# A change to a kernel

A Trainium2 kernel in raw Bass. Each change is traced through the code before it is run; then its result is given, and at the end why.

## The inputs

From the reference program:

~~~python
D_MODEL = 1024
BATCH = 1
SEQ = 512
DEPTH = 2
N_MIXERS = 2
HEAD_DIM = 64
A_Q_HEADS = 12
A_KV_HEADS = 4
A_GROUP = A_Q_HEADS // A_KV_HEADS
WINDOW = 128
BLOCK = 128
SPAN = BLOCK + 2 * WINDOW
B_HEADS = 12
GRID_W = 64
NB_ROWS_MAX = 8
NB_COLS = 16
MEM_HEADS = 4
MEM_LEN = 256
N_BUCKETS = 32
MAX_DISTANCE = 128
D_FF = -(-8 * D_MODEL // (3 * 256)) * 256
RMS_EPS = 1e-6
A_IN = (A_Q_HEADS + 2 * A_KV_HEADS + MEM_HEADS) * HEAD_DIM
B_IN = (3 * B_HEADS + MEM_HEADS) * HEAD_DIM
MIX_WIDTH = (A_Q_HEADS + MEM_HEADS) * HEAD_DIM
NEG = -1e30
DEPTH_2 = 1
CHUNK = 64
RWKV_HEAD_DIM = 64
RWKV_WIDTH = D_MODEL
RWKV_HEADS = RWKV_WIDTH // RWKV_HEAD_DIM
CONV_WIDTH = D_MODEL
CONV_KERNEL = 31
DECAY_LORA = D_MODEL // 16
A_LORA = D_MODEL // 16
V_LORA = D_MODEL // 32
G_LORA = D_MODEL // 8
D_FF_2 = -(-8 * D_MODEL // (3 * 256)) * 256
N_IN_COLS = 3 * RWKV_WIDTH + 2 * CONV_WIDTH + 2 * D_MODEL
LN_EPS = 1e-5
GN_EPS = 64e-5
_drawn_inputs = setup_inputs
def setup_inputs(seed=0):
    out = dict(first_inputs(seed))
    for name, value in second_inputs(seed + 1).items():
        if name != "x":
            out[name + "_2"] = value
    return out
def setup_inputs(seed=0):
    import zlib
    import numpy as np
    out = dict(_drawn_inputs(seed))
    spreads = {}
    factors = {'sink_a': 8.0,
     'post_ffn_norm_2': 3.04,
     'decay_w1_2': 3.373,
     'decay_w2_2': 3.676,
     'gn_w_2': 4.063,
     'gn_b_2': 48.262,
     'conv_b_2': 8.0,
     'conv_ln_b_2': 36.916,
     'conv_ln_w_2': 5.798}
    for name, (base, spread) in spreads.items():
        noise = np.random.default_rng([zlib.crc32(name.encode()), seed]).standard_normal(out[name].shape)
        drawn = base * np.exp(spread * noise) if base else spread * noise
        out[name] = __import__('jax').numpy.asarray(drawn.astype(out[name].dtype))
    for name, factor in factors.items():
        out[name] = (out[name] * factor).astype(out[name].dtype)
    return out
~~~

## The kernel

This version passes the check below. Parts that the changes do not touch are left out, as marked.

~~~python
import numpy as np
import concourse.bass as bass
from concourse import mybir
from contextlib import ExitStack
P = 128
D = 1024
KD = D // P
TOK = 512
NT = TOK // P
HD = 64
HEADS = 12
MEM = 256
# ... lines 13 to 15 left out
RH = D // HD
C = 64
NC = TOK // C
# ... lines 19 to 28 left out
GRID_R, GRID_C = 8, 64
VECS = ["norm_mem", "norm_mem", "norm_mix_pre", "norm_mix_pre", "norm_mix_post", "norm_mix_post",
        "norm_ffn_pre", "norm_ffn_pre", "norm_ffn_post", "norm_ffn_post",
        "pre_mix_norm_2", "post_mix_norm_2", "pre_ffn_norm_2", "post_ffn_norm_2",
        "decay_w0_2", "a_0_2",
        "mu_rkv_2", "mu_rkv_2", "mu_rkv_2", "mu_wag_2", "mu_wag_2", "mu_wag_2",
        "k_k_2", "k_a_2", "r_k_2", "gn_w_2", "gn_b_2", "conv_b_2", "conv_ln_w_2", "conv_ln_b_2"]
V0 = {}
for _i, _n in enumerate(VECS):
# ... lines 38 to 44 stand in the diff
    c["ident"] = np.eye(P, dtype=np.float32)
    half = np.arange(P) // HD
    c["head_ones"] = (half[:, None] == half[None, :]).astype(np.float32)
    rel = np.arange(-255, 257)
    n = -rel
    half, exact = 16, 8
    far = np.maximum(np.abs(n), 1).astype(np.float32)
# ... lines 52 to 66 left out
                ck = 16 * g - 8 + j
                if not start <= ck < start + 16:
                    m[q, ty, j, :] = NEG
    c["grid_mask"] = m.reshape(P, 3 * 256)
    i = np.arange(C)
    levels = []
    for z in (1, 2, 4, 8, 16, 32):
# ... lines 74 to 80 stand in the diff
    p = np.arange(P)
    mm[:, M_CENTER:M_BLOCKS] = (np.eye(P) - (p[:, None] // HD == p[None, :] // HD) / HD).reshape(P, 2, C)
    mm[:, M_BLOCKS, 0:NB] = p[:, None] % C // BS == np.arange(NB)[None, :]
    mm[:, M_BLOCKS, BS:2 * BS] = p[:, None] % BS == np.arange(BS)[None, :]
    c["chunk_masks"] = mm
    r = np.ones((P, TOK), np.float32)
    r[:, ::C] = 0.0
    c["chunk_starts"] = r
    return c
CONST_SHAPES = {k: v.shape for k, v in constants().items()}
# ... lines 91 to 97 left out
def build(nc, t, out, scratch):
# ... lines 99 to 102 left out
    with ctx:
# ... lines 104 to 110 left out
        def at(name, shape, offset, dt=f32):
            return nc.alloc_sbuf_tensor_at(name, shape, dt, offset=offset)
        def take(name, shape, dt=f32):
            n = 4 * int(np.prod(shape[1:]))
            o = cursor[0]
            cursor[0] = o + (n + 31) // 32 * 32
            return at(name, shape, o, dt)
        ident = take("ident", [P, P])
        head_ones = take("head_ones", [P, P])
        masks = take("masks", [P, N_MASKS, C])
# ... lines 121 to 131 left out
        decay_end = take("decay_end", [P, KD, NC])
# ... lines 133 to 151 left out
        h_off = cursor[0]
        h_hi = take("h_hi", [P, KD, TOK], f32r)
        h_lo = take("h_lo", [P, KD, TOK], f32r)
        h_sq = at("h_sq", [P, KD, TOK], h_off + 16384)
        h_out = at("h_out", [P, KD, TOK], h_off)
        big = cursor[0]
        unit = 16384
        hid_hi = at("hid_hi", [P, KF, TOK], big, f32r)
        hid_lo = at("hid_lo", [P, KF, TOK], big + KF * 2048, f32r)
        ffo = big + 2 * KF * 2048
        silu = at("silu", [P, 2, TOK], ffo)
        hid = at("hid", [P, 2, TOK], ffo + 4096)
        qT = at("qT", [P, 6, TOK], big)
        kT = at("kT", [P, 6, TOK], big + 12288)
        qmT = at("qmT", [P, 2, TOK], big + 24576)
        vtok = at("vtok", [P, 5, HEADS * HD], big + 28672)
        bias_a = at("bias_a", [P, HEADS, SPAN_A], big + 44032)
        bias_b = at("bias_b", [P, HEADS, 3, SPAN_B], big + 44032)
        so = big + 44032 + 36864
        score = at("score", [P, SCORE_BUFFERS, 388], so)
        pT = at("pT", [P, PT_BUFFERS, SPAN_A], so + SCORE_BUFFERS * 1552)
        o_raw = [at(f"o_raw{i}", [P, TOK], h_off + 16384 * i + 7 * 2048) for i in range(2)]
        rpb_raw = at("rpb_raw", [P, HEADS, 8, 32], so)
        mix_out = at("mix_out", [P, KD, TOK], big)
        mix_sq = at("mix_sq", [P, KD, TOK], big + unit)
        pre_sq = at("pre_sq", [P, KD, TOK], big + 2 * unit)
# ... lines 178 to 182 left out
        x_in = at("x_in", [P, NT, D], big)
        mem_in = at("mem_in", [P, 2, D], big + unit)
        vec_rows = at("vec_rows", [P, 4, P], big + unit + 8192)
        memT = at("memT", [P, KD, MEM], big + 2 * unit)
        mem_sq = at("mem_sq", [P, KD, MEM], big + 2 * unit + 8192)
        mem_hi = [at("mem_hi0", [P, KD, MEM], big + 57344, f32r), at("mem_hi1", [P, KD, MEM], big + 49152, f32r)]
        mem_lo = [at("mem_lo0", [P, KD, MEM], big + 65536, f32r), at("mem_lo1", [P, KD, MEM], big + unit, f32r)]
        u_rkk = at("u_rkk", [P, 2, KD, TOK], big)
        u_r, u_kk = u_rkk[:, 0, :, :], u_rkk[:, 1, :, :]
        v_first, u_w, u_k, u_b = (at(f"u_{n}", [P, KD, TOK], big + (i + 2) * unit) for i, n in enumerate(("v0", "w", "k", "b")))
        c_hi = at("c_hi", [P, KD, TOK], big + 3 * unit, f32r)
        c_lo = at("c_lo", [P, KD, TOK], big + 2 * unit, f32r)
        u_cum = at("u_cum", [P, KD, TOK], h_off)
        u_v = at("u_v", [P, KD, TOK], h_off + unit)
        x_hi = at("x_hi", [P, KD, TOK], big, f32r)
        x_lo = at("x_lo", [P, KD, TOK], big + unit, f32r)
        m_hi = at("m_hi", [P, KD, TOK], big, f32r)
        m_lo = at("m_lo", [P, KD, TOK], big + 2 * unit, f32r)
        ro = big + 6 * unit
        wk = {}
        for n, shape, o in (("mrbk", [P, 2, 2, RH, C], h_off), ("lak", [P, RH, C], big + 2 * unit),
                            ("tri", [P, RH, C], big + 2 * unit + 4096), ("z", [P, 2, 8, C], big + 2 * unit + 8192),
                            ("xx", [P, 2, 8, C], big + 2 * unit + 12288), ("lab", [P, 4, RH, C], raw_off),
                            ("bk", [P, 2, RH, C], x_off), ("triT", [P, 2, 8, C], x_off + 8192),
                            ("triT_last", [P, 2, 8, C], x_off + 12288), ("inv", [P, 4, RH, BS], x_off + 16384),
                            ("rows", [P, BS, 2, BS], x_off + 20480),
                            ("cols0", [P, BS, 2, RH], x_off + 12288), ("cols1", [P, BS, 2, RH], x_off + 22528),
                            ("uv", [P, 2, 2, RH, C], big + 3 * unit)):
            wk[n] = at("wk_" + n, shape, o)
        step_of = [at("step_of0", [P, 2 * C], x_off + 12288), at("step_of1", [P, 2 * C], x_off + 22528)]
        state = at("state", [P, KD, HD], x_off + 24576)
        sel = at("sel", [P, 2, 32], big + 98304)
        pick = [at("pick0", [P, 8, HD], big + 98304 + 768, f32r), at("pick1", [P, 8, HD], o_mem + 4096, f32r)]
        rows_hi = at("rows_hi", [P, TOK], x_off + 26624, f32r)
        rows_lo = at("rows_lo", [P, TOK], spread_off, f32r)
        rk_rows = at("rk_rows", [P, TOK], spread_off)
        y_rows = at("y_rows", [P, TOK], x_off + 20480)
        kk_hi = at("kk_hi", [P, TOK], x_off + 2112 * 8, f32r)
        kk_lo = at("kk_lo", [P, TOK], x_off + 2112 * 9, f32r)
        tmp = [at(f"tmp{i}", [P, NC, C + 1], x_off + 2112 * i) for i in range(10)]
# ... lines 223 to 226 left out
        gate_t = [u_b[:, i, :] for i in range(2)]
        z_t = [z_stage[:, i, :] for i in range(2)]
        lora_t = [u_b[:, 4 + i, :] for i in range(4)]
        end = max(ro, ffo + 8192, so + 12288 + 3072 + 2048, big + 98304 + 768 + 2048)
        assert end <= nc.sbuf_usable_end, (end, nc.sbuf_usable_end)
        ps = ctx.enter_context(nc.psum_tensor("ps", [P, 8, 512], f32))
# ... lines 233 to 329 left out
        def units(layer):
            lst = []
            for tile in range(8):
                for blk in range(NT):
                    for e in range(2):
                        u = {"tile": tile, "e": e, "blk": blk, "sink": None, "bias": None}
                        rows = slice(HD * e, HD * e + HD)
# ... lines 337 to 433 left out
            return 4 * (h & 1) + 2 * (h >> 3) + (h >> 1 & 1)
        def halves_of(kind, *key):
            return [(kind, key + (half,)) for half in range(2)]
        def inverse(j, l):
            (za, zb), (ta, tb) = halves_of("z", j, l), halves_of("turn", j, l - 1)
            return [za, ta, zb, tb]
        products = []
# ... lines 441 to 447 stand in the diff
            else:
                x0, u0, ys0, x1, u1, ys1 = [(k, i) for i in (2 * j - 2, 2 * j - 1) for k in ("x", "u", "ys")]
                products += [x0] + first + [u0] + pairs0 + middle + [ys0] + last + [x1] + pairs1 + [u1]
                products += end + [("v", j)]
                products += [ys1]
                products += [("sums", j - 2)] if j >= 2 else []
                products += [("bT", j), ("lv", j), ("kT", j)]
        x0, u0, ys0, x1, u1, ys1 = [(k, i) for i in (NC - 2, NC - 1) for k in ("x", "u", "ys")]
# ... lines 456 to 462 left out
        def parts_of(product):
            if product[0] in ("pairs", "z", "turn", "tri", "triT", "x", "sums") or product == ("ys", NC - 1):
# ... lines 465 to 475 left out
        bank_out = [sg[f"bank_out{i}"] for i in range(8)]
        def bank_clear(eng, bank):
            eng.wait_ge(bank_out[bank], outs[bank])
        def side(block):
            return slice(64 * block, 64 * block + 64)
        def written(eng, product, part=0):
            eng.wait_ge(sg["product_done"], done_at[product, part])
        def half_out(eng, kind, i, part=0):
            m = product_at[(kind, i)]
            if part in parts_of((kind, i)):
                eng.wait_ge(bank_out[2 * slot_of(m) + part], out_at[(kind, i), part])
        def product_out(eng, kind, i):
            half_out(eng, kind, i, 0)
            half_out(eng, kind, i, 1)
        def block_inverse(eng, link, batch):
            rows = wk["rows"]
            for k in range(1, BS - 1):
                n = BS - 1 - k
                shape = [P, n, 2, k]
                step = step_of[batch][:, 0:2 * n * k].rearrange("p (i q j) -> p i q j", q=2, j=k)
                below = rows[:, k + 1:, :, 0:k]
                link(eng.tensor_tensor(step, rows[:, k + 1:, :, k:k + 1].broadcast_to(shape),
                                       rows[:, k:k + 1, :, 0:k].broadcast_to(shape), ALU.mult))
# ... lines 499 to 502 left out
        def spread_blocks(eng, j):
            shape = [P, RH, NB, BS]
            return eng.tensor_tensor(wk["tri"][:, :, :].rearrange("p h (q n) -> p h q n", n=BS),
                                     wk["inv"][:, j, :, :].unsqueeze(2).broadcast_to(shape),
                                     masks[:, M_BLOCKS, 0:NB].unsqueeze(1).unsqueeze(3).broadcast_to(shape), ALU.mult)
        vec_loads = []
        i = 0
        while i < len(VECS):
# ... lines 511 to 514 left out
            else:
                a = t[name] if len(t[name].shape) == 2 else t[name][0]
# ... lines 517 to 531 left out
        out_s = at("out_s", [P, NT, D], big)
# ... lines 533 to 538 left out
        def cols_of(half):
            return slice(HALF * half, HALF * half + HALF)
# ... lines 541 to 586 left out
        def scale_by_decay(dve, k):
# ... lines 588 to 592 left out
            nc.vector.tensor_tensor(u_r[:, c, :], u_r[:, c, :], d, ALU.mult)
            dve.wait_ge(sg["b_ready"], HEAD_ORDER.index(c) + 1)
            nc.vector.tensor_tensor(kk[:, :, 1:C], kk[:, :, 1:C], by_chunk[:, :, 0:C - 1], ALU.mult)
            nc.vector.scalar_tensor_tensor(u_b[:, c, :], u_b[:, c, :], -1.0, inv, ALU.mult, ALU.mult).then_inc(sg["b_tilde"], 1)
            nc.vector.tensor_tensor(u_k[:, c, :], u_k[:, c, :], inv, ALU.mult).then_inc(sg["k_tilde"], 1)
        @block.sync
        def _(sp):
            rp = scratch["rpb_rows"]
            n_rpb = rp.shape[1]
            window = HEADS * 8 * 31
            for p, pan in enumerate(panels):
# ... lines 604 to 609 left out
                if p == 4:
                    sp.dma_start(x_in[:, :, :], t["x"][0].rearrange("(n p) d -> p n d", p=P)).then_inc(sg["x_loaded"], 16)
                    for name, dst in (("head_ones", head_ones[:, :]), ("chunk_masks", masks[:, :, :])):
# ... lines 613 to 622 left out
                        sp.wait_ge(sg[f"cum_out{i}"], 16)
                    for c in range(0, CUM_STAGES, 2):
                        sp.dma_start(u_cum[:, c:c + 2, :], scratch["cum"][:, c:c + 2, :]).then_inc(sg[f"merge_in{c // 2}"], 16)
                    sp.wait_ge(sg["v_out"], 16)
                    sp.dma_start(u_v[:, :, :], scratch["v"]).then_inc(sg["v_back"], 16)
                if p == L["rwkv_out"].p0 + 2:
                    written(sp, ("z", (NC // 2 - 1, LEVELS[1], 1)))
# ... lines 630 to 636 stand in the diff
                    product_out(sp, "x", NC - 1)
                    for c in range(KD):
                        sp.dma_start(u_kk[:, c, :], scratch["z"][c]).then_inc(sg[f"merge_in{c // 2}"], 16)
                    product_out(sp, "ys", NC - 1)
                    for c in range(KD):
                        sp.dma_start(u_w[:, c, :], scratch["z"][KD + c]).then_inc(sg[f"merge_in{c // 2}"], 16)
                    sp.dma_start(x_res[:, :, :], scratch["x"]).then_inc(sg["x_in_again"], 16)
# ... lines 644 to 647 left out
                if p == L["q0"].p0 + 4:
                    sp.wait_ge(sg["tvec_ready"], 1)
                    sp.dma_start(scratch["tvec"], tvec_s[:, None, :].broadcast_to([HEADS, 16, 512])
# ... lines 651 to 704 left out
        def _(pool):
# ... lines 706 to 804 left out
            def b_of(m):
# ... lines 806 to 808 left out
                nc.gpsimd.tensor_tensor(u_b[:, c, :], u_b[:, c, :], u_kk[:, c, :], ALU.mult).then_inc(sg["b_ready"], 1)
# ... lines 810 to 833 left out
            for j in range(NC // 2):
                product_out(pool, "lab", j)
                if j < 2:
                    pool.wait_ge(sg["blocks_read"], 1)
                for e in range(2):
                    w = wk["lab"][:, j, 8 * e:8 * e + 8, :]
                    nc.gpsimd.tensor_tensor(w, w, masks[:, M_EYE:M_EYE + 1, :].broadcast_to([P, 8, C]), ALU.add
                                            ).then_inc(sg["lab_eye"], 1)
            for j in range(1, NC // 2):
# ... lines 843 to 848 left out
            for c in range(KD):
                if c % 2 == 0:
                    product_out(pool, "bonus", c // 2)
# ... lines 852 to 854 left out
            for c in range(1, KD):
                pool.wait_ge(sg["y_scaled"], c + 1)
                nc.gpsimd.tensor_tensor(u_r[:, c, :], u_r[:, c, :], u_v[:, c, :], ALU.add).then_inc(sg["y_bonus"], 1)
            for c in range(KD):
# ... lines 859 to 861 left out
                nc.gpsimd.tensor_tensor(u_b[:, c, :], u_b[:, c, :], u_w[:, c, :], ALU.mult).then_inc(sg["conv_gated"], 1)
# ... lines 863 to 865 left out
            add_residual_in_halves("out2", u_b)
# ... lines 867 to 874 left out
        def _(act):
# ... lines 876 to 972 left out
            def joint_in_halves(name, dst, sq, gain, after):
# ... lines 974 to 1025 left out
                for c in range(4, KD):
                    square_of(c, slice(0, TOK))
# ... lines 1028 to 1209 left out
            for i, b in groups("rkv"):
                which, c = RKV_ORDER[i // KD], i % KD
                nc.scalar.activation((u_r, u_k, v_first)[which][:, c, :], ps[:, b, :], ACT.Copy,
# ... lines 1213 to 1220 left out
            def a_of(c):
                act.wait_ge(sg["pre_a"], c + 1)
                nc.scalar.activation(u_b[:, c, :], ps[:, 7, :], ACT.Sigmoid, bias=vec("a_0_2", c)
                                     ).then_inc(sg["a_ready"], 1)
            def kk_square(m):
# ... lines 1226 to 1231 left out
                nc.scalar.activation(tmp_flat[SQUARES[m]], u_k[:, c, :], ACT.Square, scale=vec("k_k_2", c)
# ... lines 1233 to 1236 left out
            def mix_of(m):
# ... lines 1238 to 1245 left out
                nc.scalar.activation(ps[:, MIX_BANKS[2 * m % 3], :], u_b[:, c, :], ACT.Identity, scale=vec("k_a_2", c),
# ... lines 1247 to 1251 left out
                nc.scalar.activation(ps[:, MIX_BANKS[(2 * m + 1) % 3], :], u_r[:, c, :], ACT.Copy, scale=vec("r_k_2", c)
# ... lines 1253 to 1324 left out
            for m, (kind, i) in enumerate(products):
                slot = slot_of(m)
                for part in parts_of((kind, i)):
# ... lines 1328 to 1330 left out
                    if kind == "ys" and part == 0:
                        written(act, product)
                        nc.scalar.activation(u_k[:, :, i * C:(i + 1) * C], src, ACT.Square).then_inc(sg["y_sq"], 1)
                        nc.scalar.activation(u_r[:, :, i * C:(i + 1) * C], src, ACT.Copy).then_inc(bank_out[bank], 1)
                    if kind == "sums":
# ... lines 1336 to 1338 left out
                        nc.scalar.activation(y_rows[:, i * P:(i + 1) * P], ps[:, bank, 0:P], ACT.Sqrt, scale=1.0 / HD,
                                             bias=eps[:, 2:3]).then_inc(bank_out[bank], 1)
# ... lines 1341 to 1344 left out
                    if kind == "v":
                        written(act, product, part)
                        for cb in range(2):
                            ins = nc.scalar.activation(wk["uv"][side(1 - cb), i % 2, cb, part::2, :], src[side(1 - cb)], ACT.Copy)
                        ins.then_inc(bank_out[bank], 1)
                    if kind in ("bT", "kT"):
                        written(act, product, part)
                        for cb in range(2):
                            to = side(cb if kind == "bT" else 1 - cb)
                            ins = nc.scalar.activation(wk["bk"][to, cb, 8 * part:8 * part + 8, :], src[side(cb)], ACT.Copy)
                        ins.then_inc(bank_out[bank], 1)
                    if kind == "lv":
                        written(act, product, part)
                        nc.scalar.activation(wk["xx"][:, part, :, :], src, ACT.Copy).then_inc(bank_out[bank], 1)
                    if kind == "u":
                        written(act, product, part)
                        dst = wk["uv"][side(i % 2), i // 2 % 2, i % 2, :, :].rearrange("p (f q k) n -> p q f (k n)", f=2, q=2)
                        nc.scalar.activation(dst[:, part], ps[side(i % 2), bank, :].rearrange("p (f m) -> p f m", f=2), ACT.Copy
                                             ).then_inc(bank_out[bank], 1)
                        if i == NC - 1 and part == 1:
                            act.wait_ge(sg["y_rec"], 3)
                            product_out(act, "bonus", 3)
                            rows_high(rows_hi[:, 0:3 * P], y_rows[:, 0:3 * P])
                    if kind in ("turn", "triT") or kind == "tri" and i[1] == 1:
                        half = i[-1]
                        written(act, product)
                        dst = (wk["tri"][:, 8:16, :].rearrange("p (k b) n -> p b k n", b=2) if kind == "tri" else
                               wk[{"turn": "triT", "triT": "triT_last"}[kind]][:, :, 4 * half:4 * half + 4, :])
                        nc.scalar.activation(dst, ps[:, bank:bank + 2, 0:4 * C].rearrange("p b (k n) -> p b k n", n=C), ACT.Copy
                                             ).then_inc(bank_out[bank], 1)
# ... lines 1375 to 1379 left out
            for c in range(KD):
                act.wait_ge(sg["t_ready"], n["t"] + c + 1)
                nc.scalar.activation(h_hi[:, c, :], u_r[:, c, :], ACT.Copy).then_inc(hh, 1)
# ... lines 1383 to 1397 left out
            joint_in_halves("out2", u_b, u_k, lambda c: vec("pre_ffn_norm_2", c), "gu2")
# ... lines 1399 to 1404 left out
        def _(dve):
# ... lines 1406 to 1457 left out
            def scaled_out(name, dst, scale=1.0, beside=None, width=TOK):
# ... lines 1459 to 1461 left out
                for i in range(l.groups):
# ... lines 1463 to 1466 left out
                    to = dst(i)
                    if name in ("q1", "k1", "v1", "qm1"):
                        to = to.rearrange("p (c r) -> p c r", r=GRID_R)
                    nc.vector.scalar_tensor_tensor(to, by_column(ps[:, b, 0:width]), scale, by_column(spread_s[:, 0:width]),
# ... lines 1471 to 1785 left out
            for i in range(3 * KD):
                which, c = RKV_ORDER[i // KD], i % KD
                g = L["rkv"].g0 + i
                u = (u_r, u_k, v_first)[which]
# ... lines 1790 to 1837 left out
            def kk_of(m):
                c = HEAD_ORDER[m]
                dve.wait_ge(sg["kk_spread"], m + 1)
                nc.vector.scalar_tensor_tensor(u_kk[:, c, :], u_k[:, c, :], vec("k_k_2", c), ps[:, 5 + m % 2, :],
                                               ALU.mult, ALU.mult).then_inc(sg["kk_ready"], 1)
            def rk_of(m):
                c = HEAD_ORDER[m]
                dve.wait_ge(sg["k_mix"], 2 * m + 1)
                nc.vector.tensor_tensor(u_k[:, c, :], u_k[:, c, :], ps[:, MIX_BANKS[2 * m % 3], :], ALU.mult
# ... lines 1847 to 1851 left out
                nc.vector.tensor_tensor(rk_buffer(m), u_k[:, c, :], ps[:, MIX_BANKS[(2 * m + 1) % 3], :], ALU.mult
# ... lines 1853 to 1855 left out
            for k in range(2):
                rows = ident[:, :].rearrange("p (q r) -> p q r", r=32)[:, :, 2 * k:2 * k + 2]
                nc.vector.tensor_copy(pick[k][:, :, :].rearrange("p (q e) n -> p q e n", e=2),
                                      rows.unsqueeze(3).broadcast_to([P, 4, 2, HD])).then_inc(sg["pick_ready"], 1)
# ... lines 1860 to 1867 left out
                kk_of(m)
            for m in range(KD):
                rk_of(m)
            for c in range(KD):
                scale_by_decay(dve, c)
            def heads(bank):
                return ps[:, bank, :].rearrange("p (h n) -> p h n", n=C)
# ... lines 1875 to 1883 stand in the diff
                block, chosen = lab[:, :, q * BS:q * BS + BS], masks[:, M_BLOCKS, q:q + 1]
                if q == 0:
                    for j in (2 * batch, 2 * batch + 1):
                        product_out(dve, "lab", j)
                    if batch:
                        dve.wait_ge(sg["lab_eye"], 8)
                        link(nc.vector.tensor_scalar(by_row, block, chosen, None, ALU.mult))
                        return
                added = by_row if q else masks[:, M_BLOCKS, BS:2 * BS].unsqueeze(1).broadcast_to([P, 2 * RH, BS])
# ... lines 1893 to 1898 left out
            def turn_blocks(batch):
                nc.vector.transpose(wk["rows"][:, :, :, :], wk[f"cols{batch}"][:, :, :, :]).then_inc(sg["blocks_turned"], 1)
                dve.wait_ge(sg["blocks_turned"], batch + 1)
            def beside(product):
# ... lines 1903 to 1921 left out
                if product == ("u", NC - 1):
                    dve.wait_ge(sg["rows_hi"], 3)
                    y_low(0, 3)
            def y_inverse(j):
                if j < 3:
                    product_out(dve, "sums", j)
                rows = y_rows[:, j * P:(j + 1) * P]
                nc.vector.reciprocal(rows, rows).then_inc(sg["y_rec"], 1)
            def y_low(j0, j1):
                part = slice(j0 * P, j1 * P)
                nc.vector.tensor_tensor(rows_lo[:, part], y_rows[:, part], rows_hi[:, part].bitcast(f32), ALU.subtract
                                        ).then_inc(sg["rows_lo"], 1)
            def blocks_back(batch):
                nc.vector.transpose(wk["inv"][:, 2 * batch:2 * batch + 2, :, :].rearrange("p j h n -> p n j h"),
                                    wk["rows"][:, :, :, :].rearrange("p i q j -> p j q i")).then_inc(sg["blocks_back"], 1)
            def lab_out(m, part):
                j, bank = products[m][1], 2 * slot_of(m) + part
                written(dve, ("lab", j), part)
                dst = wk["lab"][:, j, :, :].rearrange("p (g e b) n -> p e b g n", e=2, b=2)[:, part]
                nc.vector.tensor_tensor(dst, ps[:, bank, :].rearrange("p (b g n) -> p b g n", b=2, n=C),
                                        mask(M_STRICT, [P, 2, 4, C]), ALU.mult).then_inc(bank_out[bank], 1)
# ... lines 1943 to 1960 left out
            for m, (kind, i) in enumerate(products):
                if m < EARLY:
                    continue
                slot = slot_of(m)
                for part in parts_of((kind, i)):
                    bank = 2 * slot + part
                    product = (kind, i)
                    two = ps[:, 2 * slot:2 * slot + 2, 0:4 * C]
# ... lines 1969 to 1981 stand in the diff
                        written(dve, product)
                        nc.vector.tensor_tensor(wk["z"][:, :, 4 * half:4 * half + 4, :],
                                                two.rearrange("p b (k n) -> p b k n", n=C),
                                                mask(M_LOW + l - LEVELS[0], [P, 2, 4, C]), ALU.mult).then_inc(bank_out[bank], 1)
                    elif kind == "tri" and i[1] == 0:
                        written(dve, product)
                        nc.vector.tensor_copy(wk["tri"][:, 0:8, :].rearrange("p (k b) n -> p b k n", b=2),
                                              two.rearrange("p b (k n) -> p b k n", n=C)).then_inc(bank_out[bank], 1)
                    elif kind == "x":
                        written(dve, product)
                        product_out(dve, "lv", i // 2)
                        x = wk["xx"][:, i % 2, :, :].rearrange("p (e k) n -> p e (k n)", e=2)
                        nc.vector.tensor_tensor(x, two, x, ALU.add).then_inc(bank_out[bank], 1)
                    elif kind == "bonus":
                        written(dve, product, part)
                        v = u_v[:, 2 * i + part, :]
                        nc.vector.tensor_tensor(v, v, ps[:, bank, :], ALU.mult).then_inc(bank_out[bank], 1)
                    elif kind == "ys" and part == 1:
                        written(dve, product, part)
                        link(nc.vector.tensor_tensor(state[:, :, :], state[:, :, :], heads(bank), ALU.add))
                        nc.vector.tensor_tensor(state[:, :, :], state[:, :, :], decay_end[:, :, i:i + 1].broadcast_to([P, KD, HD]),
                                                ALU.mult).then_inc(bank_out[bank], 1)
                beside((kind, i))
            def low_of_y(c):
                dve.wait_ge(hh, parts_before(10) + c + 1)
                nc.vector.tensor_tensor(h_lo[:, c, :], u_r[:, c, :], h_hi[:, c, :].bitcast(f32), ALU.subtract
# ... lines 2008 to 2016 left out
            product_out(dve, "ys", NC - 1)
            def scale_y(c):
                dve.wait_ge(sg["y_spread"], c + 1)
                nc.vector.scalar_tensor_tensor(u_r[:, c, :], u_r[:, c, :], vec("gn_w_2", c), ps[:, Y_SPREAD_BANKS[c % 2], :],
                                               ALU.mult, ALU.mult).then_inc(sg["y_scaled"], 1)
            def gate_y(c):
                dve.wait_ge(sg["gate_done"], c + 1)
                nc.vector.tensor_tensor(u_r[:, c, :], u_r[:, c, :], ps[:, GATE_BANKS[c % 2], :], ALU.mult
# ... lines 2025 to 2028 left out
            link(nc.vector.tensor_tensor(u_r[:, 0, :], u_r[:, 0, :], u_v[:, 0, :], ALU.add))
# ... lines 2030 to 2039 left out
            for c in range(KD):
# ... lines 2041 to 2047 left out
                nc.vector.tensor_tensor(u_kk[:, c, :], u_kk[:, c, :], u_b[:, c, :], ALU.add).then_inc(sg["t_ready"], 1)
# ... lines 2049 to 2051 left out
            ffn(("out2", u_b, u_k, lambda c: vec("post_mix_norm_2", c)), 12, lambda c: vec("pre_ffn_norm_2", c), "2")
# ... lines 2053 to 2075 left out
        def _(pe):
# ... lines 2077 to 2093 left out
            def token_spread(read_by, count, blocks=NT):
# ... lines 2095 to 2098 left out
                for j in range(blocks):
                    last = nc.tensor.matmul(ps[:, 5, j * P:(j + 1) * P], tok_stat[:, 1, j:j + 1].broadcast_to([P, P]),
# ... lines 2101 to 2145 left out
            def pair_chunk(name, k):
                l = L[name]
                for i in range(2):
                    last = three(l.g0 + i, l.p0 + i, k, operand(name, l, k, i, 0), slice(0, TOK), k == 0, k == KD - 1)
# ... lines 2150 to 2153 left out
            def project(name, width=TOK, between=None, within=None, gates_read=None, begun=False):
# ... lines 2155 to 2161 left out
                for i in range(2 if name in PAIRED else 0, l.groups - 2 if name in IN_HALVES else l.groups):
# ... lines 2163 to 2165 left out
                    for q in range(l.per_group):
# ... lines 2167 to 2177 left out
                        for k in range(pan.kc):
# ... lines 2179 to 2185 left out
                            last = three(g, p, k, operand(name, l, k, i, q), slice(0, width), q == 0 and k == 0,
# ... lines 2187 to 2190 left out
            def joint_in_halves(name, sq, after):
# ... lines 2192 to 2206 left out
                def spread(half):
# ... lines 2208 to 2210 left out
                    for j in (2 * half, 2 * half + 1):
                        last = nc.tensor.matmul(ps[:, (5, 7)[half], j * P:(j + 1) * P],
                                                tok_stat[:, 1, j:j + 1].broadcast_to([P, P]), ident[:, :],
# ... lines 2214 to 2280 left out
            def attention(layer):
# ... lines 2282 to 2286 left out
                def spread_sums(tile):
# ... lines 2288 to 2290 left out
                    for blk in range(NT):
                        for e in range(2):
                            last = nc.tensor.matmul(ps[side(e), 6 + k, blk * P:(blk + 1) * P],
                                                    row_sum[:, tile % 4, 2 * blk + e:2 * blk + e + 1].broadcast_to([P, HD]),
# ... lines 2295 to 2313 left out
                def with_values(k):
# ... lines 2315 to 2320 left out
                    for j in range(count):
                        for e in range(2):
                            off, m, v = ul[k + e]["v"][j]
                            ins = nc.tensor.matmul(
                                ps[side(e), 6 + tile % 2, blk * P:(blk + 1) * P], v,
# ... lines 2326 to 2484 left out
            def spread_of_heads(c, bank, hi, lo):
                two = pick[c // 4][:, 2 * (c % 4):2 * (c % 4) + 2, :].rearrange("p e n -> p (e n)")
                nc.tensor.matmul(ps[:, bank, :], two, hi[:, :], start=True, stop=False)
                return nc.tensor.matmul(ps[:, bank, :], two, lo[:, :], start=False, stop=True)
# ... lines 2489 to 2514 left out
            def tokens(j, cb):
                return slice((2 * j + cb) * C, (2 * j + cb + 1) * C)
            def lab_product(j, banks):
                for c in range(KD):
                    column = slice(lab_column(c) * C, lab_column(c) * C + C)
                    for e in range(2):
                        for cb in range(2):
                            last = nc.tensor.matmul(ps[side(cb), banks[e], column], u_b[side(e), c, tokens(j, cb)],
                                                    u_kk[side(e), c, tokens(j, cb)], start=True, stop=True)
# ... lines 2524 to 2533 left out
            def y_sums(bank, i):
                for c in range(KD):
                    q, k = c % 4, c // 4
                    last = nc.tensor.matmul(ps[32 * q:32 * q + 32, bank, 0:P], sel[:, k, :], u_k[:, c, i * P:(i + 1) * P],
                                            start=k == 0, stop=k == 1)
                return last
            for m, (kind, i) in enumerate(products):
                if m < EARLY:
                    continue
                slot = slot_of(m)
                banks = (2 * slot, 2 * slot + 1)
                for bank, count in zip(banks, before_at[m]):
                    if count:
                        pe.wait_ge(bank_out[bank], count)
# ... lines 2548 to 2560 stand in the diff
                    for c in range(KD):
                        for e in range(2):
                            center = masks[side(e), M_CENTER + e, :]
                            for cb in range(2):
                                last = nc.tensor.matmul(ps[side(1 - cb), banks[e], c * C:(c + 1) * C],
                                                        u_v[side(e), c, tokens(i, cb)], center, start=True, stop=True)
                            if c == KD - 1:
                                last.then_inc(sg["product_done"], 1)
                elif kind in ("bT", "kT"):
                    for c in range(KD):
                        both = (u_b if kind == "bT" else u_k)[:, c, 2 * i * C:(2 * i + 2) * C]
                        last = nc.tensor.transpose(ps[:, banks[c // 4], c % 4 * P:(c % 4 + 1) * P], both, ident[:, :])
                        if c % 4 == 3:
                            last.then_inc(sg["product_done"], 1)
                elif kind == "x":
                    pe.wait_ge(sg["state_clear"], 1)
                    if i:
                        half_out(pe, "ys", i - 1, 1)
                    for column in range(4):
# ... lines 2580 to 2586 stand in the diff
                elif kind == "u":
                    j, cb = i // 2, i % 2
                    product_out(pe, "x", i)
                    for half in range(2):
                        half_out(pe, "triT", (j, half))
# ... lines 2592 to 2614 stand in the diff
                elif kind == "z":
                    j, l, half = i
                    if l == LEVELS[0]:
                        pe.wait_ge(sg["lab_eye"], 2 * j + 2)
                        pe.wait_ge(sg["tri_first"], j + 1)
                    else:
                        half_out(pe, "tri", (j, half))
                    for k in range(4):
                        for cb in range(2):
                            for second in range(2):
                                h = 8 * half + 4 * second + k
                                last = nc.tensor.matmul(ps[side(second), banks[cb], k * C:(k + 1) * C], wk["lab"][side(cb), j, place(h), :],
                                                        wk["tri"][side(cb), place(h), :], start=True, stop=True)
                    last.then_inc(sg["product_done"], 1)
                elif kind == "turn":
                    j, l, half = i
                    if l == LEVELS[0]:
                        half_out(pe, "tri", (j, half))
                    else:
                        pe.wait_ge(sg["tri_first"], j + 1)
                    for k in range(4):
                        for cb in range(2):
                            both = wk["tri"][side(cb), 8 * half + 2 * k:8 * half + 2 * k + 2, :].rearrange("p b n -> p (b n)")
                            last = nc.tensor.transpose(ps[:, banks[cb], k * C:(k + 1) * C], both, ident[side(cb), side(cb)])
                    last.then_inc(sg["product_done"], 1)
                elif kind == "tri":
                    j, half = i
                    half_out(pe, "z", (j, LEVELS[0], half))
                    half_out(pe, "turn", (j, LEVELS[0] - 1, half))
                    for k in range(4):
                        for cb in range(2):
                            for second in range(2):
                                at_h = (side(second), cb, 4 * half + k)
                                last = nc.tensor.matmul(ps[side(cb), banks[second], k * C:(k + 1) * C], wk["triT"][at_h],
                                                        wk["z"][at_h], start=True, stop=True)
                    last.then_inc(sg["product_done"], 1)
                elif kind == "triT":
                    j, half = i
                    half_out(pe, "z", (j, LEVELS[1], half))
                    half_out(pe, "turn", (j, LEVELS[0], half))
                    for k in range(4):
# ... lines 2656 to 2668 stand in the diff
                                             u_r[side(e), c, i * C:(i + 1) * C], start=(c == 0), stop=False)
                    product_out(pe, "u", i)
                    product_out(pe, "v", j)
                    for h in range(RH):
                        c, e = h // 2, h % 2
                        last = nc.tensor.matmul(ps[side(e), banks[0], c * C:(c + 1) * C], wk["uv"][:, j % 2, cb, h, :],
                                                wk["mrbk"][:, j % 2, cb, h, :], start=False, stop=(c == KD - 1))
                    last.then_inc(sg["product_done"], 1)
                    if 1 in parts_of((kind, i)):
                        product_out(pe, "bT", j)
                        product_out(pe, "kT", j)
                        for h in range(RH):
                            c, e = h // 2, h % 2
                            last = nc.tensor.matmul(ps[side(e), banks[1], c * C:(c + 1) * C], wk["bk"][:, cb, h, :],
                                                    wk["uv"][:, j % 2, cb, h, :], start=True, stop=True)
                        last.then_inc(sg["product_done"], 1)
                else:
                    for part in parts_of((kind, i)):
                        bank = banks[part]
# ... lines 2688 to 2705 left out
            pe.wait_ge(sg["y_sq"], NC)
# ... lines 2707 to 2725 left out
            joint_in_halves("out2", u_k, "gu2")
# ... lines 2727 to 2743 left out
def kernel(**inputs):
# ... lines 2745 to 2753 left out
    for name, a in arrays.items():
        t[name[3:]] = nc.dram_tensor(name, a.shape, f32, kind="ExternalInput").ap()
# ... lines 2756 to 2759 left out
    t["rpb"] = nc.dram_tensor("in_rpb", padded.shape, f32, kind="ExternalInput").ap()
    scratch = {}
    for name, shape in (("tvec", (HEADS, 16, 512)), ("rpb_rows", (16, 8 * (HEADS * 8 * 31 + 16) + 16)), ("x", (P, KD, TOK)), ("z", (2 * KD, P, TOK)), ("v", (P, KD, TOK)), ("cum", (P, KD, TOK)),
                        ("conv", (KD, P, TOK))):
        scratch[name] = nc.dram_tensor("scratch_" + name, shape, f32, kind="Internal").ap()
# ... lines 2765 to 2768 left out
~~~

## The check

Each version is built for the chip and then run in the instruction-level simulator with its race detector on. The run must end, and the outputs must be finite and agree with the reference within bounds. A version can fail by a data race, a semaphore race, a deadlock, NaN or inf, wrong values, a read of memory that it has not written, or a refusal by the build. The simulator fills memory that was never written with NaN and refuses most reads of bytes that still belong to an earlier tile. The race detector takes semaphore waits and drains, with what follows from them, as order. Queue order serves between TensorE's matmuls and transposes, except in the row-tile case below; on another engine it does not order a compute instruction's write after an earlier compute instruction's read, whatever the distance. It also counts as data races, when nothing orders them, two engines on one PSUM bank and 32-partition quadrant, reads included; two matmuls from different row tiles of one tiling mode into one bank and quadrant; and two Pool instructions in which different Q7 cores both read or both write the same 16 partitions, the cores being counted from each operand's start partition. A wait on an engine's compute instruction covers its earlier compute instructions. Most reads of SBUF or PSUM bytes last written under another tensor's name are refused, padding included.

## Change 1, to the kernel above

~~~diff
--- before.py
+++ after.py
@@ -38,7 +38,7 @@
     V0.setdefault(_n, _i)
 V_DW = 32
 N_VEC = 64
-M_STRICT, M_INCL, M_LOW, M_EYE, M_CENTER, M_BLOCKS, N_MASKS = 0, 1, 2, 4, 5, 7, 8
+M_STRICT, M_INCL, M_LOW, M_EYE, M_CENTER, M_BLOCKS, N_MASKS = 0, 2, 4, 6, 7, 9, 10
 BS, NB = 16, 4
 def constants():
     c = {}
@@ -74,7 +74,7 @@
         bs, bt = i[:, None] // z, i[None, :] // z
         levels.append((bt == bs + 1) & (bs % 2 == 0))
     eye = np.eye(C, dtype=bool)
-    lists = [i[:, None] < i[None, :], i[:, None] <= i[None, :]]
+    lists = 2 * [i[:, None] < i[None, :]] + 2 * [i[:, None] <= i[None, :]]
     lists += [(level | eye).T for level in levels[4:]] + [eye]
     mm = np.zeros((P, N_MASKS, C), np.float32)
     mm[:, :M_CENTER] = np.stack([np.concatenate([a, a], 0) for a in lists], 1)
@@ -441,7 +441,7 @@
         for j in range(NC // 2):
             first, last = inverse(j, LEVELS[0]), inverse(j, LEVELS[1])
             middle, end = halves_of("tri", j), halves_of("triT", j)
-            pairs0, pairs1 = halves_of("pairs", j, 0), halves_of("pairs", j, 1)
+            pairs0, pairs1 = [[("pairs", (j, q)) for q in two] for two in ((0, 1), (2, 3))]
             if j == 0:
                 products += [("lab", 0), ("lab", 1), ("v", 0), ("bT", 0), ("kT", 0), ("lab", 2), ("lab", 3)]
                 products += first + pairs0 + middle + pairs1 + last + [("lv", 0)] + end
@@ -630,7 +630,7 @@
                 if p == L["rwkv_out"].p0 + 6:
                     for par in range(2):
                         sp.wait_ge(sg[f"z_out{par}"], 16 * 3 * KD // 2)
-                    product_out(sp, "pairs", (NC // 2 - 1, 1, 1))
+                    product_out(sp, "pairs", (NC // 2 - 1, 3))
                     product_out(sp, "bT", NC // 2 - 1)
                     for c in range(KD):
                         sp.dma_start(u_b[:, c, :], scratch["conv"][c]).then_inc(sg[f"merge_in{c // 2}"], 16)
@@ -1875,9 +1875,8 @@
             def mask(i, shape):
                 m = masks[:, i:i + 1, :]
                 return (m if len(shape) == 3 else m.unsqueeze(1)).broadcast_to(shape)
-            def mask4(i, parts):
-                m = masks[parts, i:i + 1, :].unsqueeze(1)
-                return m.broadcast_to([m.shape[0], 2, 4, C])
+            def mask_two(i):
+                return masks[:, i:i + 2, :].rearrange("p a n -> p (a n)").unsqueeze(1)
             def gather(batch, q):
                 lab = wk["lab"][:, 2 * batch:2 * batch + 2, :, :].rearrange("p j h n -> p (j h) n")
                 by_row = wk[f"cols{batch}"][:, :, :, :].rearrange("p t j h -> p (j h) t")
@@ -1969,13 +1968,14 @@
                     if kind == "lab":
                         lab_out(m, part)
                     elif kind == "pairs":
-                        j, cb, half = i
+                        j, q = i
                         written(dve, product)
-                        by_head = ps[:, bank:bank + 2, :].rearrange("p e (c n) -> p e c n", n=2 * C)
-                        dst = wk["mrbk"][:, j % 2, cb, 8 * half:8 * half + 8, :].rearrange("p (c e) n -> p e c n", e=2)
-                        nc.vector.tensor_tensor(dst, by_head[:, :, :, 0:C], mask4(M_INCL, slice(0, P)), ALU.mult)
-                        dst = wk["lak"][side(1 - cb), 8 * half:8 * half + 8, :].rearrange("p (c e) n -> p e c n", e=2)
-                        nc.vector.tensor_tensor(dst, by_head[side(1 - cb), :, :, C:2 * C], mask4(M_STRICT, side(1 - cb)), ALU.mult
+                        dst = wk["mrbk"][:, j % 2, :, 4 * q:4 * q + 4, :].rearrange("p b (c e) n -> p c b (e n)", c=2)
+                        nc.vector.tensor_tensor(dst, ps[:, bank:bank + 2, 0:4 * C].rearrange("p c (b n) -> p c b n", b=2),
+                                                mask_two(M_INCL).unsqueeze(1).broadcast_to([P, 2, 2, 2 * C]), ALU.mult)
+                        dst = wk["lak"][:, 4 * q:4 * q + 4, :].rearrange("p (c e) n -> p c (e n)", c=2)
+                        nc.vector.tensor_tensor(dst, ps[:, bank:bank + 2, 4 * C:6 * C],
+                                                mask_two(M_STRICT).broadcast_to([P, 2, 2 * C]), ALU.mult
                                                 ).then_inc(bank_out[bank], 1)
                     elif kind == "z":
                         j, l, half = i
@@ -2548,13 +2548,19 @@
                 if kind == "lab":
                     lab_product(i, banks)
                 elif kind == "pairs":
-                    j, cb, half = i
-                    for c in range(4 * half, 4 * half + 4):
+                    j, q = i
+                    for c in (2 * q, 2 * q + 1):
+                        bank = banks[c % 2]
                         for e in range(2):
-                            dst, at_c = ps[:, banks[e], c % 4 * 2 * C:(c % 4 + 1) * 2 * C], tokens(j, cb)
-                            nc.tensor.matmul(dst[side(cb), 0:C], u_b[side(e), c, at_c], u_r[side(e), c, at_c], start=True, stop=True)
-                            last = nc.tensor.matmul(dst[side(1 - cb)].rearrange("p (w n) -> p w n", w=2), u_k[side(e), c, at_c],
-                                                    u_rkk[side(e), :, c, at_c], start=True, stop=True)
+                            for cb in range(2):
+                                to = slice((2 * cb + e) * C, (2 * cb + e + 1) * C)
+                                nc.tensor.matmul(ps[side(cb), bank, to], u_b[side(e), c, tokens(j, cb)],
+                                                 u_r[side(e), c, tokens(j, cb)], start=True, stop=True)
+                        for e in range(2):
+                            for cb in range(2):
+                                to = ps[side(1 - cb), bank, :].rearrange("p (w n) -> p w n", n=C)[:, 2 * cb + e:5 + e:4 - 2 * cb, :]
+                                last = nc.tensor.matmul(to, u_k[side(e), c, tokens(j, cb)], u_rkk[side(e), :, c, tokens(j, cb)],
+                                                        start=True, stop=True)
                     last.then_inc(sg["product_done"], 1)
                 elif kind == "v":
                     pe.wait_ge(sg["v_back"], 16)
@@ -2580,7 +2586,7 @@
                         for e in range(2):
                             for second in range(2):
                                 h = 8 * (column // 2) + 4 * second + 2 * (column % 2) + e
-                                last = nc.tensor.matmul(ps[side(second), banks[e], column * C:(column + 1) * C],
+                                last = nc.tensor.matmul(ps[side(second ^ i % 2), banks[e], column * C:(column + 1) * C],
                                                         u_kk[side(e), h // 2, i * C:(i + 1) * C], state[side(e), h // 2, :],
                                                         start=True, stop=True)
                     last.then_inc(sg["product_done"], 1)
@@ -2592,23 +2598,22 @@
                     for column in range(8):
                         for second in range(2):
                             h = 8 * (column // 4) + 4 * second + column % 4
-                            r = side(second)
+                            r = side(second ^ cb)
                             last = nc.tensor.matmul(ps[side(cb), banks[second], column * C:(column + 1) * C],
                                                     wk["triT_last"][r, cb, column, :], wk["xx"][r, cb, xx_slot(h), :],
                                                     start=True, stop=True)
                             if column == 7:
                                 last.then_inc(sg["product_done"], 1)
                 elif kind == "lv":
-                    for cb in range(2):
-                        for half in range(2):
-                            half_out(pe, "pairs", (i, cb, half))
+                    for q in range(4):
+                        half_out(pe, "pairs", (i, q))
                     product_out(pe, "v", i)
                     for column in range(8):
                         for cb in range(2):
                             for second in range(2):
                                 h = 8 * (column // 2 % 2) + 4 * second + 2 * (column % 2) + column // 4
                                 r = side(1 - cb)
-                                last = nc.tensor.matmul(ps[side(second), banks[cb], column * C:(column + 1) * C],
+                                last = nc.tensor.matmul(ps[side(second ^ cb), banks[cb], column * C:(column + 1) * C],
                                                         wk["lak"][r, h, :], wk["uv"][r, i % 2, cb, h, :], start=True, stop=True)
                             if column == 7:
                                 last.then_inc(sg["product_done"], 1)
@@ -2656,13 +2661,13 @@
                         for cb in range(2):
                             for second in range(2):
                                 at_h = (side(second), cb, 4 * half + k)
-                                last = nc.tensor.matmul(ps[side(second), banks[cb], k * C:(k + 1) * C], wk["z"][at_h],
+                                last = nc.tensor.matmul(ps[side(second ^ cb), banks[cb], k * C:(k + 1) * C], wk["z"][at_h],
                                                         wk["triT"][at_h], start=True, stop=True)
                     last.then_inc(sg["product_done"], 1)
                 elif kind == "ys":
                     j, cb = i // 2, i % 2
-                    for half in range(2):
-                        half_out(pe, "pairs", (j, cb, half))
+                    for q in range(4):
+                        half_out(pe, "pairs", (j, q))
                     for c in range(KD):
                         for e in range(2):
                             nc.tensor.matmul(ps[side(e), banks[0], c * C:(c + 1) * C], state[side(e), c, :],
~~~

### Trace

1. The hunks, in order.
 - Constants: `M_STRICT … N_MASKS` become 0, 2, 4, 6, 7, 9, 10. `masks` grows from 8 to 10 columns of 64 floats.
 - `lists` holds the strict and inclusive masks twice each.
 - Products: the key of `pairs` goes from (j, cb, half) to (j, q), with q 0..3. `pairs0` holds q 0, 1 and `pairs1` holds q 2, 3.
 - SP waits on `("pairs", (3, 3))` before loading `u_b`.
 - `mask4` becomes `mask_two`.
 - The DVE evacuation of `pairs` writes `mrbk` for both cb and `lak` for all partitions.
 - The PE part of `pairs` selects its bank by `c % 2` instead of `e`, with new columns.
 - `x` has output side `second ^ i % 2`.
 - `u` has operand side `second ^ cb`.
 - `lv` waits on four `pairs` products and has output side `second ^ cb`.
 - `triT` has output side `second ^ cb`.
 - `ys` waits on four `pairs` products.

2. Do the masks still line up? `lists` has 2 + 2 + 2 (levels[4:], z = 16 and 32) + 1 = 7 entries, and `mm[:, :M_CENTER]` has 7 places. Center takes 7:9 and blocks take 9, so 10 columns suffice. `mask(M_LOW + l - LEVELS[0], …)` reaches 4 and 5, the two levels. `M_EYE` = 6 is the eye. `CONST_SHAPES` follows `constants()`. The growth is 2·64·4 = 512 bytes per partition, and the space total cannot be formed because lines are left out. Values close.

3. Shapes of the evacuation. `mask_two(M_INCL)` is columns 2 and 3, contiguous, giving [P,1,128]; with another `unsqueeze(1)` it broadcasts to [P,2,2,128]. The source `ps[:, bank:bank+2, 0:4*C]`, split with b = 2, is [P,2,2,128]. The destination `mrbk[:, j % 2, :, 4*q:4*q+4, :]` is rearranged to p c b (e n), where e steps 64 and n steps 1, so (e n) merges: [P,2,2,128]. The second instruction has source [P,2,128], and `lak` heads 4q..4q+3 give [P,2,128]. Each takes one PSUM input and one SBUF input, which is legal on VectorE. Closed.

4. Which bytes does `pairs` write in PSUM? For q = 0, c = 0 goes to `banks[0]` and c = 1 to `banks[1]`; for q = 3, c = 6 and 7 do the same. The `u_b` matmuls write `side(cb)`, column block 2cb+e: blocks 0, 1 on partitions 0–63 and blocks 2, 3 on 64–127. The `u_k` matmul slices `[2*cb+e : 5+e : 4-2*cb]`.
 - cb=0: e=0 gives blocks 0, 4; e=1 gives 1, 5, on partitions 64–127.
 - cb=1: e=0 gives 2, 4; e=1 gives 3, 5, on partitions 0–63.
 Blocks 0–5 are thus fully written on all 128 partitions, each exactly once. Block 2b+e holds head 2c+e of chunk b, as the destination expects. Blocks 4, 5 carry `u_kk` on side(1-cb), which is what `lak` needs. No unwritten read and no wrong value. `start=True` clears only bits, and no group here accumulates, so the shared bank loses no sums.

5. Does the new bank choice keep row tiles apart? The stationary operands are `u_b[side(e), c, tokens(j, cb)]` and `u_k[side(e), …]`: K = 64, row tile 0 for e=0 and row tile 64 for e=1. The output's column tile is `side(cb)` or `side(1-cb)`. The old code wrote `ps[:, banks[e], …]`, so each row tile had its own bank. The new code has `bank = banks[c % 2]`, the same for both e.
 First trip, q = 0, c = 0, slot s, in issue order:
 - e=0, cb=0: rows 0–63, output partitions 0–63, bank 2s, columns 0:64.
 - e=0, cb=1: rows 0–63, output 64–127, bank 2s, columns 128:192.
 - e=1, cb=0: rows 64–127, output 0–63, bank 2s, columns 64:128.
 - e=1, cb=1: rows 64–127, output 64–127, bank 2s, columns 192:256.
 The first and third are from different row tiles of the same 64×64 tiling, into bank 2s, quadrants 0 and 1. The second and fourth meet in quadrants 2 and 3. The `u_k` matmuls repeat the pattern.

6. Is anything ordering them? Between these matmuls there is no wait; the only semaphore act is `last.then_inc(sg["product_done"], 1)` after the whole product. The Trainium skill's PSUM page says different row tiles cannot access one PSUM bank at the same time, that software must synchronise them, and that on trn2 such a pair in one bank × quadrant raises the collision error. Disjoint columns do not help, since the rule goes by bank and quadrant. The check says that queue order does not serve across row tiles and names exactly this pair a data race.

7. Could K = 64 at these positions be one row tile? No: `side(0)` and `side(1)` start at partitions 0 and 64, and the Trainium skill's TensorE page takes the row tile from the operands' start partition. The two can run concurrently.

8. Do the other changed products have the same fault?
 - `x`: rows `side(e)`, bank `banks[e]`; one row tile per bank.
 - `u`: for a fixed cb, row second^cb goes to bank `banks[second]`; one row tile per bank.
 - `lv`: rows side(1-cb), bank `banks[cb]`; one per bank.
 - `triT`: in bank cb, row `second` goes to quadrant pair second^cb, so the two row tiles keep apart.
 - `ys`: `state[side(e)]` goes to `side(e)`, apart; the later matmuls into that bank use all 128 rows, another mode.
 Only `pairs` mixes.

9. Is the side swap consistent? `lv` puts head group `second` on side second^cb of `xx[:, cb]`. `x` adds onto the same side with i % 2 = cb. `triT_last[:, cb]` has the same swap, and `u` reads both at `r = side(second ^ cb)`. Values agree.

10. Reuse of `lak`: `lv` of j-1 is earlier in `products` than `pairs` of j. MATMULs complete in program order, so DVE's `written(dve, product)` covers its reads. The SP wait on (3, 3) is the last `pairs` product. Both close. Whether `beside` names the old `pairs` keys stands in left-out lines.

11. Ranking: the layout, masks and waits trace through. The fault is in the first `pairs` product after the lab products: e=0 and e=1 write one bank and quadrant from two row tiles with nothing between. It is fixed by the code on every schedule and is met before any output. The forecast is a reported data race, a PSUM bank conflict between TensorE row tiles.

Verdict before the run: it fails with a data race (chance of passing: 5 in 100).

### Result

The version failed with a data race.

~~~text
PsumBankConflict: PSUM bank conflict (core 0): PE WRITE(ps) and the earlier PE WRITE(ps) both use PSUM bank 0, partitions 0-31, and nothing orders them: the earlier instruction is PE instruction #7864 and engine PE is only synchronized with PE instructions through #7831. PSUM collision: two Tensor Engine matmuls from different row tiles (stationary operands at SBUF partitions 0 and 64, tiling mode 64x64) write the same PSUM bank quadrant (partitions 0-63 and 0-63) without ordering. The PE array runs different row tiles of one tiling mode concurrently; on trn2 this is NRT error 1004 (PSUM_COLLISION) at 4 or more fp32 columns per matmul and silently wrong sums at 1-2 columns.
Prior Instruction I-19066 :  PE Matmult wait:S[bank_out1]>=1 out=[dt.float32@ps_set:[[4096, 64], [1, 64]]] in=[dt.float32@u_rkk_114_set:[[8192, 64], [1, 64]], dt.float32@u_b_118_set:[[4096, 64], [1, 64]]] start_tensor_calc=True stop_tensor_calc=True tile_size=(64, 64) tile_position=(0, 0) 
Current Instruction I-19068 :  PE Matmult out=[dt.float32@ps_set+64:[[4096, 64], [1, 64]]] in=[dt.float32@u_rkk_114_set+524288:[[8192, 64], [1, 64]], dt.float32@u_b_118_set+262144:[[4096, 64], [1, 64]]] start_tensor_calc=True stop_tensor_calc=True tile_size=(64, 64) tile_position=(64, 0) 
~~~

## Trying a fix

Step 5 found this: #19066 is e=0 at tile_position (0, 0), #19068 is e=1 at (64, 0), both in bank 0. A repair must give each row tile its own bank, so only `pairs` columns and the head order of `mrbk` and `lak` move.

~~~diff
--- before.py
+++ after.py
@@ -433,4 +433,6 @@
         def xx_slot(h):
             return 4 * (h & 1) + 2 * (h >> 3) + (h >> 1 & 1)
+        def pair_place(h):
+            return h & 12 | (h & 1) << 1 | h >> 1 & 1
         def halves_of(kind, *key):
             return [(kind, key + (half,)) for half in range(2)]
@@ -2551,13 +2553,13 @@
                     j, q = i
                     for c in (2 * q, 2 * q + 1):
-                        bank = banks[c % 2]
+                        odd = c % 2
                         for e in range(2):
                             for cb in range(2):
-                                to = slice((2 * cb + e) * C, (2 * cb + e + 1) * C)
-                                nc.tensor.matmul(ps[side(cb), bank, to], u_b[side(e), c, tokens(j, cb)],
+                                to = slice((2 * cb + odd) * C, (2 * cb + odd + 1) * C)
+                                nc.tensor.matmul(ps[side(cb), banks[e], to], u_b[side(e), c, tokens(j, cb)],
                                                  u_r[side(e), c, tokens(j, cb)], start=True, stop=True)
                         for e in range(2):
                             for cb in range(2):
-                                to = ps[side(1 - cb), bank, :].rearrange("p (w n) -> p w n", n=C)[:, 2 * cb + e:5 + e:4 - 2 * cb, :]
+                                to = ps[side(1 - cb), banks[e], :].rearrange("p (w n) -> p w n", n=C)[:, 2 * cb + odd:5 + odd:4 - 2 * cb, :]
                                 last = nc.tensor.matmul(to, u_k[side(e), c, tokens(j, cb)], u_rkk[side(e), :, c, tokens(j, cb)],
                                                         start=True, stop=True)
@@ -2615,5 +2617,5 @@
                                 r = side(1 - cb)
                                 last = nc.tensor.matmul(ps[side(second ^ cb), banks[cb], column * C:(column + 1) * C],
-                                                        wk["lak"][r, h, :], wk["uv"][r, i % 2, cb, h, :], start=True, stop=True)
+                                                        wk["lak"][r, pair_place(h), :], wk["uv"][r, i % 2, cb, h, :], start=True, stop=True)
                             if column == 7:
                                 last.then_inc(sg["product_done"], 1)
@@ -2678,5 +2680,5 @@
                         c, e = h // 2, h % 2
                         last = nc.tensor.matmul(ps[side(e), banks[0], c * C:(c + 1) * C], wk["uv"][:, j % 2, cb, h, :],
-                                                wk["mrbk"][:, j % 2, cb, h, :], start=False, stop=(c == KD - 1))
+                                                wk["mrbk"][:, j % 2, cb, pair_place(h), :], start=False, stop=(c == KD - 1))
                     last.then_inc(sg["product_done"], 1)
                     if 1 in parts_of((kind, i)):
~~~

Rows `side(e)` now write only `banks[e]`. Bank e, block 2·cb + c % 2 goes to place 4q + 2e + c % 2 through the unchanged evacuation, and `pair_place` reads head 4q + 2(c % 2) + e from there. Both still take two instructions with three free dimensions. Remaining risks are a left-out reader of `mrbk` or `lak`, left-out uses of the old `pairs` keys, and the 512 added mask bytes; none looks likely. Chance of passing: 85 in 100.

The patched version passed the check.

The patched version passed, in the simulator and not on a chip. The patch cures the fault: each row tile has its own bank, and no wait is added. It keeps the regrouped evacuation and gives up only plain head order inside each group of four in `mrbk` and `lak`. The cause's "#19066" and "#19068" are instruction names I-19066 and I-19068, and its "only" leaves out the changed bank choice. Its "must" is too strict: separate quadrants, as in `triT`, or a wait would also satisfy the check. The evacuation is two instructions in all, one for each tensor; the one into `mrbk` has three free dimensions and the one into `lak` has two. The left-out lines bring no fault that the check finds.

## Why change 1 failed

The rule is in the message and on the Trainium skill's PSUM page: different row tiles may not use one bank at the same time, and software must order them. It goes by bank and quadrant, so disjoint columns do not help. Before the change, `ps[:, banks[e], …]` gave each row tile one bank; `bank = banks[c % 2]` sends both row tiles to the same bank and quadrants with no wait between them.

A chip would be harmed: the skill page measured error 1004 from 4 fp32 columns per matmul, and these have at least 64.

The trace in hindsight. Steps 5 and 6 decided it, and the run stopped at the first and third matmuls that step 5 lists. Recounted: 10 mask columns, 512 bytes of growth, blocks 0–5 each written once on all 128 partitions, and (3, 3) as the last `pairs` key all hold.

Steps 8 and 9, on the other products' row tiles and the side swap, follow from the printed code. The patched version keeps those lines and passed as a whole; none was tested alone. Step 2 left the space total open and step 10 left `beside` open. The failing version already ran past the build, so space sufficed, and the pass shows no fault from `beside`. No second fault appeared.

To carry over. When a change regroups matmuls with operands of 64 or 32 rows over PSUM banks, list for each bank and quadrant the start partition of every stationary operand written there without a wait. Two different row tiles of one tiling mode can collide there even at disjoint columns.
